# A change to a kernel

A Trainium2 kernel in Tile. Each change is traced through the code before it is run; then its result is given, and at the end why.

## The inputs

From the reference program:

~~~python
D_MODEL = 1024
BATCH = 1
SEQ = 2048
DEPTH = 1
GRID_W = 64
CTX_LEN = 256
SSD_HEAD_DIM = 64
D_SSD = D_MODEL
SSD_HEADS = D_SSD // SSD_HEAD_DIM
D_STATE = 128
D_CONV = 5
CHUNK = 128
D_POOL = D_MODEL
POOL_WINDOWS = (2, 4, 8, 16)
N_POOL_GROUPS = len(POOL_WINDOWS)
POOL_GROUP_DIM = D_POOL // N_POOL_GROUPS
D_MIX = D_SSD + D_POOL
D_XBC = D_SSD + 2 * D_STATE
D_IN_PROJ = D_SSD + D_XBC + 2 * SSD_HEADS + D_POOL
D_FF = ((8 * D_MODEL // 3 + 255) // 256) * 256
DEEPNORM_ALPHA = (2 * DEPTH) ** 0.25
DEEPNORM_BETA = (8 * DEPTH) ** -0.25
LN_EPS = 1e-5
kernel_name = 'hybrid_ssd_pool_deepnorm_dit_block'
_first_inputs = setup_inputs
_narrow_inputs = setup_inputs
~~~

The reference program's inputs, by name, type and shape:

~~~text
x: float32 [1, 2048, 1024]
c: float32 [1, 1024]
ctx: float32 [1, 256, 1024]
c_ctx: float32 [1024]
emb_ln_g: float32 [1024]
emb_ln_b: float32 [1024]
w_ada: float32 [1, 1024, 6144]
b_ada: float32 [1, 6144]
in_proj: float32 [1, 1024, 3360]
conv_w: float32 [1, 5, 1280]
conv_b: float32 [1, 1280]
dt_bias: float32 [1, 2, 16]
a_log: float32 [1, 2, 16]
d_skip: float32 [1, 16]
ssd_norm_g: float32 [1, 1024]
pool_w: float32 [1, 4, 256, 256]
pool_scale: float32 [1, 1024]
w_out: float32 [1, 2048, 1024]
ln1_g: float32 [1, 1024]
ln1_b: float32 [1, 1024]
w_gate: float32 [1, 1024, 2816]
w_up: float32 [1, 1024, 2816]
w_down: float32 [1, 2816, 1024]
ln2_g: float32 [1, 1024]
ln2_b: float32 [1, 1024]
~~~

## The kernel

This version passes the check below. Parts that the changes do not touch are left out, as marked.

~~~python
import math
from contextlib import ExitStack
import concourse.bass as bass
import concourse.tile as tile
from concourse import mybir
from concourse._compat import with_exitstack
F32 = mybir.dt.float32
F32R = mybir.dt.float32r
I32 = mybir.dt.int32
AF = mybir.ActivationFunctionType
ALU = mybir.AluOpType
P = 128
D = 1024
KB = D // P
T = 2048
NCH = T // P
TC = 256
NCC = TC // P
H = 16
HD = 64
DFF = 2816
NFF = DFF // P
EPS = 1e-5
ALPHA = 2.0 ** 0.25
O_X, O_B, O_C, O_DT, O_U = 1024, 2048, 2176, 2304, 2336
WINDOWS = (2, 4, 8, 16)
ROWS, COLS = 32, 64
C_L = 6 * P + 4 * 96
C_R = C_L + 2 * P
@with_exitstack
def hybrid_block_kernel(ctx: ExitStack, tc: tile.TileContext, a: dict, out: bass.AP, dbg=None):
    nc = tc.nc
    mult, add, sub, amin = ALU.mult, ALU.add, ALU.subtract, ALU.min
    dram = ctx.enter_context(tc.tile_pool(name="dram", bufs=1, space=bass.MemoryType.DRAM))
    cst = ctx.enter_context(tc.tile_pool(name="cst", bufs=1))
    small = ctx.enter_context(tc.tile_pool(name="small", bufs=2))
    def psum(n, *bufs):
        psm = ExitStack()
        return [psm] + [psm.enter_context(tc.tile_pool(name=f"{m}{n}", bufs=b, space=bass.MemoryType.PSUM, reuse_waits="tile"))
                        for m, b in zip(("pmm", "ptr", "pss"), bufs)]
    psm, pmm, ptr, pss = psum(0, 4, 2, 2)
    def pool(name, side="left"):
        return tc.tile_pool(name=name, bufs=1, side=side, reuse_waits="tile")
    def ps_mm():
        return pmm.tile([P, 512], F32, tag="mm", name="mm")
    def ps_tr():
        return ptr.tile([P, 512], F32, tag="tr", name="tr")
    def ps_ss():
        return pss.tile([P, 512], F32, tag="ss", name="ss")
    def load(dst, src):
        nc.sync.dma_start(dst, src)
    def store(dst, src):
        nc.scalar.dma_start(dst, src)
    def f32(ap):
        return ap.bitcast(F32)
    def mm(ps, lhsT, rhs, start, stop):
        nc.tensor.matmul(ps, lhsT=lhsT, rhs=rhs, start=start, stop=stop)
    def mm3(ps, lh, ll, rh, rl, nk, tick=None):
        for k in range(nk):
            mm(ps, lh(k), rh(k), k == 0, False)
            mm(ps, lh(k), rl(k), False, False)
            mm(ps, ll(k), rh(k), False, k == nk - 1)
            if tick is not None:
                tick(k)
    def rsqrt(v, n, tag):
        r = small.tile([P, n], F32, tag=tag + "r", name=tag + "r")
        nc.gpsimd.tensor_tensor(out=r, in0=v, in1=mhalf[:, 0:n], op=ALU.pow)
        return r
    def ln_stats(x, st, mv):
        nc.vector.bn_stats(out=st[:, 0, :], in_=x[:, 0:512])
        nc.vector.bn_stats(out=st[:, 1, :], in_=x[:, 512:1024])
        nc.vector.bn_aggr(out=mv, in_=st)
    mhalf = cst.tile([P, 2], F32, name="mhalf")
    nc.gpsimd.memset(mhalf, -0.5)
    cvec = small.tile([P, 2, 8], F32, tag="cvec", name="cvec", bufs=1)
    store(cvec[:, 0, :], a["c"].rearrange("o (p k) -> p (o k)", p=P))
    store(cvec[:, 1, :], a["c_ctx"].rearrange("(p k) -> p k", p=P))
    sil = cst.tile([P, 8, 32], F32, name="sil")
    nc.gpsimd.memset(sil, 0.0)
    nc.scalar.activation(out=sil[:, :, 0:2], in_=cvec.rearrange("p r k -> p k r"), func=AF.Silu)
    con = cst.tile([P, 2 * P], F32, name="con")
    tri = cst.tile([P, 4 * P], F32, name="tri")
# ... lines 83 to 85 left out
    ident, m_one = con[:, 0:P], con[:, P:2 * P]
    m_ui, m_li, m_us, m_ls = (tri[:, i * P:(i + 1) * P] for i in range(4))
    vr = ExitStack()
    vrow = vr.enter_context(pool("vr")).tile([P, P], F32, name="vrow")
# ... lines 90 to 97 left out
    vt = cst.tile([P, P], F32, name="vt")
# ... lines 99 to 102 left out
    v_embg, v_embb, v_l1g, v_l1b, v_psc, v_ng = (vt[:, 8 * i:8 * i + 8] for i in range(6))
    hv = cst.tile([P, 80], F32, name="hv")
# ... lines 105 to 108 left out
    aneg = cst.tile([P, 32], F32, name="aneg")
    nc.scalar.activation(out=aneg, in_=hv[:, 32:64], func=AF.Exp)
    nc.vector.tensor_scalar(out=aneg, in0=aneg, scalar1=-1.0, scalar2=None, op0=mult)
    xbc_d = dram.tile([T, D + P], F32, name="xbc_d")
    bt_d = dram.tile([P, T], F32, name="bt_d")
    ct_d = dram.tile([P, T], F32, name="ct_d")
    dp_d = dram.tile([D, T], F32, name="dp_d")
    sz_d = dram.tile([D, T], F32, name="sz_d")
    w_d = dram.tile([NCH, P, H * P], F32, name="w_d")
    base_d = dram.tile([T, D], F32, name="base_d")
    hb_d = dram.tile([NCH * P, D], F32, name="hb_d")
    rr_d = dram.tile([4, 3, NCH * H, 64], F32, name="rr_d")
    ll_d = dram.tile([NCH * H, 4, 4, 64], F32, name="ll_d")
    x1_d = dram.tile([T, D], F32, name="x1_d")
    y_d = dram.tile([2, 7, 512, 512], F32, name="y_d")
    hid_d = dram.tile([7, 2, DFF // 2, 512], F32, name="hid_d")
    tw_d = dram.tile([7, DFF // 2, 512], F32, name="tw_d")
    g_d = dram.tile([2, D], F32, name="g_d")
    w_ada = a["w_ada"].rearrange("o (p k) n -> p (o k) n", p=P)
    b_ada = a["b_ada"]
    class AdaRows:
        def __init__(self, g, wpool, kq, bufs):
            self.g, self.wpool = g, wpool
            self.src = wpool, kq, bufs
            self.ps, self.ws = None, []
            put = nc.gpsimd.dma_start if g == 0 else load
            self.brow = wpool.tile([P, 512], F32, tag="brow", name="brow", bufs=1)
            nc.gpsimd.memset(self.brow, 0.0)
            for q in range(4):
                c0 = g * 2048 + q * 512
                put(self.brow[32 * q:32 * q + 2, :], b_ada[:, c0:c0 + 512].rearrange("o n -> (o n)").partition_broadcast(2))
        def fetch(self, kk):
            wpool, kq, bufs = self.src
            for q in range(4):
                c0 = self.g * 2048 + q * 512
                w = wpool.tile([P, kq, 512], F32, tag="wada", name="wada", bufs=bufs)
                load(w, w_ada[:, kk:kk + kq, c0:c0 + 512])
                self.ws.append((kk, q, w))
        def step(self):
            if self.ps is None:
                self.ps = ps_mm()
            ws, self.ws = self.ws[:4], self.ws[4:]
            for k in range(ws[0][2].shape[1]):
                for kk, q, w in ws:
                    mm(self.ps[32 * q:32 * q + 32, :], sil[:, kk + k, :], w[:, k, :], kk + k == 0, kk + k == KB - 1)
        def rows(self):
            rows = self.wpool.tile([P, 512], F32, tag="rows", name="rows", bufs=1)
            nc.vector.tensor_tensor(out=rows, in0=self.ps, in1=self.brow, op=add)
            return rows
    def ada_cols(rows, q0, nq, dst):
        pt = ps_tr()
        for b in range(4):
            nc.tensor.transpose(pt[:, b * P:(b + 1) * P], rows[:, b * P:(b + 1) * P], ident)
        view = pt.rearrange("p (b q x) -> p b q x", b=4, q=4)
        for r in range(2):
            nc.vector.tensor_copy(dst[:, r].rearrange("p s (q b) -> p b (s q) ", b=4),
                                  view[:, :, q0:q0 + nq, r])
    mod2 = cst.tile([P, 2, 2, 8], F32, name="mod2")
    mod1 = cst.tile([P, 2, 2, 8], F32, name="mod1")
    modA = cst.tile([P, 2, 8], F32, name="modA")
    modB = cst.tile([P, 2, 8], F32, name="modB")
    stat = cst.tile([P, NCH, 2], F32, name="stat")
    coef_d = dram.tile([P, 3, NCH, 32], F32, name="coef_d")
    ctx_d = [dram.tile([P, NCC, n], F32, name=f"ctx_d{n}_{i}") for i, n in enumerate((D + P, 32, 32))]
    hf0 = dram.tile([P, D], F32, name="hf0")
    hb0 = dram.tile([P, D], F32, name="hb0")
    def ln_h(src, t0, r, tp, parts, o, keep):
        st = small.tile([P, 2, 2, 6], F32, tag="st", name="st")
        mv = small.tile([P, 2, 2], F32, tag="mv", name="mv")
        ve = small.tile([P, 2], F32, tag="ve", name="ve")
        xs = []
        for i in range(2):
            x = tp.tile([P, D], F32, tag="lnx", name="lnx", bufs=6)
# ... lines 182 to 190 left out
        nm = small.tile([P, 2], F32, tag="nm", name="nm")
# ... lines 192 to 200 left out
        HT, LT = parts()
        for k in range(KB):
# ... lines 203 to 205 left out
            h = tp.tile([P, 256], F32, tag="h32", name="h32", bufs=3)
# ... lines 207 to 215 left out
    def load_w(wp, c0, split=0):
        raw = wp.tile([P, KB, P], F32, tag="wraw", name="wraw", bufs=2)
        load(raw, in_proj[:, :, c0:c0 + P])
        wh = wp.tile([P, KB, P], F32R, tag="wh", name="wh", bufs=2)
        wl = wp.tile([P, KB, P], F32R, tag="wl", name="wl", bufs=2)
        nc.scalar.copy(wh, raw)
        if split:
            nc.vector.tensor_tensor(out=wl[:, 0:split], in0=raw[:, 0:split], in1=f32(wh[:, 0:split]), op=sub)
        nc.gpsimd.tensor_tensor(out=wl[:, split:], in0=raw[:, split:], in1=f32(wh[:, split:]), op=sub)
        return wh, wl
    def load_wdt(wp):
        raw = wp.tile([P, KB, 32], F32, tag="h32", name="dtraw", bufs=3)
        load(raw, in_proj[:, :, O_DT:O_DT + 32])
        wd = wp.tile([P, KB, 64], F32R, tag="wdt", name="wdt", bufs=1)
        nc.scalar.copy(wd[:, :, 0:32], raw)
        nc.vector.tensor_tensor(out=wd[:, :, 32:64], in0=raw, in1=f32(wd[:, :, 0:32]), op=sub)
        return wd
    def proj(w, HT, LT, n, tick=None):
        ps = ps_mm()
        wh, wl = w
        mm3(ps[:, 0:n], lambda k: wh[:, k, :], lambda k: wl[:, k, :], lambda k: HT[:, k, :], lambda k: LT[:, k, :], KB, tick)
        return ps
    def proj_dt(wd, HT, LT, nt, tp, dst, tick=None):
        n = nt * P
        ps = ps_mm()
# ... lines 241 to 245 left out
        d = tp.tile([P, 514], F32, tag="cv", name="dts", bufs=3)[0:64]
        nc.scalar.copy(d[:, 0:n], ps[0:64, 0:n])
        pt = ps_tr()
        for i in range(nt):
            nc.tensor.transpose(pt[:, i * 64:(i + 1) * 64], d[:, i * P:(i + 1) * P], ident[0:64, 0:64])
        dd = lnp.tile([P, 4, 64], F32, tag="h32", name="dtd", bufs=3)
        nc.scalar.copy(dd[:, 0:nt, :], pt[:, 0:nt * 64].rearrange("p (i x) -> p i x", x=64))
        nc.vector.tensor_tensor(out=dst, in0=dd[:, 0:nt, 0:32], in1=dd[:, 0:nt, 32:64], op=add)
    def atanh2(s, z, q):
        v = nc.vector
        v.tensor_tensor(out=q, in0=z, in1=z, op=mult)
        v.tensor_scalar(out=s, in0=q, scalar1=2.0 / 17.0, scalar2=None, op0=mult)
        for m in (15, 13, 11, 9, 7, 5, 3):
            v.scalar_tensor_tensor(out=s, in0=s, scalar=2.0 / m, in1=q, op0=add, op1=mult)
            if m in (13, 7):
                yield
        v.scalar_tensor_tensor(out=s, in0=s, scalar=2.0, in1=z, op0=add, op1=mult)
    def softplus(x, n, tp):
        e, z, q, s = (tp.tile([P, n, 32], F32, tag=tag, name=tag, bufs=1) for tag in ("spe", "spz", "spq", "sps"))
# ... lines 265 to 276 left out
    def ssd_coef(dt, n, tp, ac, ea, we, cd):
        dta = tp.tile([P, n, 32], F32, tag="dta", name="dta", bufs=1)
        nc.vector.tensor_tensor(out=dta[:, 0:n, :], in0=dt, in1=aneg.unsqueeze(1).broadcast_to([P, n, 32]), op=mult)
        def sums(mf, mb):
            ps = ps_ss()
            v = ps[:, 0:n * 32].rearrange("p (c h) -> p c h", h=32)
            for lo, m in ((0, mf), (16, mb)):
                mm(v[:, :, lo:lo + 16], m, dta[:, 0:n, lo:lo + 16], True, True)
            return v
        if ac is not None:
            v = sums(m_ui, m_li)
            nc.scalar.activation(out=ea, in_=v, func=AF.Exp)
            mid = tp.tile([P, 2, P], F32, name="mid")
# ... lines 290 to 297 left out
    def conv(dst, raw, n, blk):
        def w(d):
            c = 58 + d * 10 + blk
            return vt[:, c:c + 1]
        nc.gpsimd.tensor_scalar(out=dst, in0=raw[:, 0:n], scalar1=w(0), scalar2=vt[:, 48 + blk:49 + blk], op0=mult, op1=add)
        for d in range(1, 5):
            nc.vector.scalar_tensor_tensor(out=dst, in0=raw[:, d:d + n], scalar=w(d), in1=dst, op0=mult, op1=add)
        nc.scalar.activation(out=dst, in_=dst, func=AF.Silu)
    def heads(ap):
        return ap.rearrange("p (h d) -> p h d", d=HD)
    def bch(ap, n=H, m=HD):
        return ap.unsqueeze(2).broadcast_to([P, n, m])
    def add_state(hn, hp, dec, xw, bt):
        if hp is not None:
            nc.vector.tensor_tensor(out=heads(hn), in0=heads(hp), in1=bch(dec), op=mult)
        for g in range(2):
            ps = ps_ss()
            s = slice(g * 512, (g + 1) * 512)
            mm(ps, bt, xw[:, s], True, True)
            if hp is not None:
                nc.vector.tensor_tensor(out=hn[:, s], in0=hn[:, s], in1=ps, op=add)
            else:
                nc.vector.tensor_copy(hn[:, s], ps)
# ... lines 321 to 324 left out
    HT, LT = [], []
    def h_tiles(hp, i):
        HT.append(hp.tile([P, KB, 512], F32R, tag=f"H{i}", name=f"HT{i}"))
        LT.append(hp.tile([P, KB, 512], F32R, tag=f"L{i}", name=f"LT{i}"))
    h_tiles(hpa, 0)
    sw = ExitStack()
    wp = sw.enter_context(pool("wp", "right"))
# ... lines 332 to 334 left out
    dtv = cst.tile([P, NCH, 32], F32, name="dtv")
# ... lines 336 to 338 left out
    CH = cx.tile([P, KB, TC], F32R, name="CH")
    CL = cx.tile([P, KB, TC], F32R, name="CL")
# ... lines 341 to 358 left out
    xtc = cx.tile([P, NCC, D + P], F32, name="xtc")
    dtc = cx.tile([P, NCC, 32], F32, name="dtc")
    wec = cx.tile([P, NCC, 32], F32, name="wec")
    cdc = cx.tile([P, NCC, 32], F32, name="cdc")
# ... lines 363 to 368 left out
    def run_late(n):
        while len(late) > n:
            late.pop(0)()
# ... lines 372 to 374 left out
    def ln_gen(i):
        if Ahead.gens[i] is None:
            Ahead.gens[i] = ln_h(x_in, i * 256, 0, lnp, lambda: (HT[i // 2], LT[i // 2]), (i % 2) * 256, True)
        return Ahead.gens[i]
    def ln_step():
        if Ahead.at // 2 == len(HT) or Ahead.at == 8:
            return
        next(ln_gen(Ahead.at))
        Ahead.n += 1
        if Ahead.n in (1, 3) and Ahead.at < 6:
            next(ln_gen(Ahead.at + 2))
        if Ahead.n == KB:
            Ahead.at, Ahead.n = Ahead.at + 1, 0
    def need(i):
        while Ahead.at < i:
            ln_step()
    def tick(n, m=0):
        def f(k):
            if k % n == n - 1 and k >= m:
                ln_step()
        return f
# ... lines 396 to 418 left out
    def ctx_tok(cv, blk):
        pt = ps_tr()
        for i in range(NCC):
            nc.tensor.transpose(pt[:, i * P:(i + 1) * P], cv[:, i * P:(i + 1) * P], ident)
        nc.scalar.copy(xtc[:, :, blk * P:(blk + 1) * P], pt[:, 0:TC].rearrange("p (i x) -> p i x", x=P))
    def ctx_conv(ps, blk):
        raw = cx.tile([P, TC + 4], F32, tag="craw", name="craw", bufs=2)
        nc.gpsimd.memset(raw[:, 0:2], 0.0)
        nc.gpsimd.memset(raw[:, TC + 2:TC + 4], 0.0)
        nc.scalar.copy(raw[:, 2:TC + 2], ps[:, 0:TC])
        cv = cx.tile([P, TC], F32, tag="ccv", name="ccv", bufs=3)
        conv(cv, raw, TC, blk)
        late.append(lambda: ctx_tok(cv, blk))
        run_late(2)
    def ctx_block(blk, nxt):
        ps = proj(first.pop(), CH, CL, TC, tick(2))
        first.append(load_w(wp, O_X + nxt * P, 4))
        ctx_conv(ps, blk)
        ada_step()
# ... lines 438 to 441 left out
        for ps, (wh, wl) in zip(pf, ws):
# ... lines 443 to 466 left out
    def ctx_states():
        with pool("cz", "right") as cz:
            xtc = cz.tile([P, NCC, D + P], F32, name="xtc2")
            wec = cz.tile([P, NCC, 32], F32, name="wec2")
            cdc = cz.tile([P, NCC, 32], F32, name="cdc2")
            for i, t in enumerate((xtc, wec, cdc)):
                load(t, ctx_d[i])
            for dr, order, dst in ((0, (0, 1), hf0), (1, (1, 0), hb0)):
                hprev = None
                for c in order:
                    xw = cz.tile([P, D], F32, tag="cxw", name="cxw", bufs=1)
                    nc.vector.tensor_tensor(out=heads(xw), in0=heads(xtc[:, c, 0:D]), in1=bch(wec[:, c, dr * H:dr * H + H]), op=mult)
                    yield
                    hn = cz.tile([P, D], F32, tag="chs", name="chs", bufs=2)
# ... lines 481 to 487 left out
    def conv_main(st, s, ps, blk):
        cvp = cvq["p"]
        raw = cvp.tile([P, 518], F32, tag="raw", name="raw", bufs=cvq["raw"])
# ... lines 491 to 495 left out
        if s < 3:
            st["end"] = small.tile([P, 4], F32, tag="end", name="end", bufs=4)
# ... lines 498 to 500 left out
        cv = cvp.tile([P, 514], F32, tag="cv", name="cv", bufs=cvq["cv"])
# ... lines 502 to 509 left out
    def conv_tok(cv, s, j0, t0, blk):
        cvp = cvq["p"]
        tk = cvp.tile([P, 4, P], F32, tag="tk", name="tk", bufs=cvq["tk"])
        pt = ps_tr()
# ... lines 514 to 526 left out
        if s == 3:
            pe = ps_tr()
            nc.tensor.transpose(pe[0:2, 0:P], cv[:, 512:514], ident)
            te = cvp.tile([2, P], F32, tag="te", name="te", bufs=1)
# ... lines 531 to 554 left out
    class Scores:
        def __init__(self, kp):
            self.kp, self.n, self.bc, self.done = kp, 0, {}, []
            self.lt, self.rt = [], []
            con_ = kp.tile([P, 1024], F32, tag="e1", name="scon", bufs=3)
            load(con_, a["consts"][:, C_L:C_L + 1024])
            for b in range(3):
                self.lt.append(kp.tile([P, 2, 2 * P], F32R, name=f"slt{b}"))
                self.rt.append(kp.tile([P, 3, 2, 256], F32R, name=f"srt{b}"))
# ... lines 564 to 569 left out
            own = small.tile([P, 64], F32, tag="own", name="own", bufs=1)
# ... lines 571 to 575 left out
        def fetch_bc(self, c):
            if c >= NCH:
                return
            rows_c = slice(c * P, (c + 1) * P)
            bc = self.bc[c] = self.kp.tile([P, 2, P], F32, tag="bc", name="bc", bufs=2)
            load(bc[:, 0, :], bt_d[:, rows_c])
            load(bc[:, 1, :], ct_d[:, rows_c])
        def fetch(self, n):
            if n >= 2 * NCH:
                return
            lt, rt = f32(self.lt[n % 3]), f32(self.rt[n % 3])
            h = slice(8 * n, 8 * n + 8)
            load(lt[32:48], ll_d[h].rearrange("(g h) r b j -> (h r) g (b j)", g=2))
            load(rt[0:4].rearrange("r b g x -> r b (g x)"), rr_d[:, :, h].rearrange("r b h i -> r b (h i)"))
        def flush(self):
            for o, t in self.done:
                load(o, t)
            self.done = []
        def step(self):
# ... lines 595 to 597 left out
            if g0 == 0:
# ... lines 599 to 601 left out
                cb = self.cb = kp.tile([P, 2, 64], F32, tag="cb", name="cb", bufs=2)
# ... lines 603 to 608 left out
            e1 = kp.tile([P, 2, 2, 4, 64], F32, tag="e1", name="e1", bufs=3)
            lt, rt = self.lt[n % 3], self.rt[n % 3]
            e2 = kp.tile([P, 2, 4, 64], F32, tag="e2", name="e2", bufs=1)
# ... lines 612 to 615 left out
            for g in range(2):
# ... lines 617 to 621 left out
                nc.gpsimd.tensor_tensor(out=e1[:, g, 0], in0=e1[:, g, 0], in1=self.skip[g0 // 2][:, 4 * g:4 * g + 4], op=add)
            self.fetch(n + 2)
            wv = w_d[c].rearrange("j (g b x) -> j g b x", g=4, b=2)[:, g0:g0 + 2]
            ev = e1.rearrange("p g b h i -> p g b (h i)")
            self.done = [(wv[0:64], ev[0:64]), (wv[64:P, :, 1], ev[64:P, :, 0]), (wv[64:P, :, 0], ev[64:P, :, 1])]
    def log(out_, x, tp):
        e, m, z, q = (tp.tile([P, NCH, 32], F32, tag=t, name=t, bufs=1) for t in ("spe", "spz", "spq", "sps"))
# ... lines 629 to 642 left out
    def dt_stage():
        with pool("dtp", "right") as dtp:
            yield
            acum, eac, wend, cdec = (dtp.tile([P, NCH, 32], F32, name=n) for n in ("acum0", "eac0", "wend0", "cdec0"))
# ... lines 647 to 651 left out
            lnd = dtp.tile([P, NCH, 32], F32, tag="dta", name="lnd", bufs=1)
            yield from log(lnd, dtv, dtp)
            dirs = dtp.tile([P, 2, 2, NCH, H], F32, name="dirs")
# ... lines 655 to 659 left out
            for i in range(2):
                for d in range(2):
                    for half in range(2):
                        rows = slice(half * P, (half + 1) * P)
                        pt = ps_tr()
                        nc.tensor.transpose(pt[:, 0:P], dirs[:, i, d, 8 * half:8 * half + 8, :].rearrange("p c h -> p (c h)"), ident)
                        t = dtp.tile([P, 2, P], F32R, tag="dirt", name="dirt", bufs=2)
                        nc.scalar.copy(t[:, 0], pt[:, 0:P])
                        nc.vector.tensor_tensor(out=t[:, 1], in0=pt[:, 0:P], in1=f32(t[:, 0]), op=sub)
                        if i == 0:
                            neg = dtp.tile([P, 2, P], F32, tag="dirn", name="dirn", bufs=1)
# ... lines 671 to 679 left out
    def x_block(blk, between=None):
        w = load_w(wp, O_X + blk * P)
        st = {}
        for s in range(4):
            late.append(conv_main(st, s, proj(w, HT[s], LT[s], 512), blk))
            run_late(2)
            if between is not None:
                between()
    stage = dt_stage()
    next(stage)
    def dt_step():
        for _ in range(3):
            next(stage, None)
# ... lines 693 to 698 left out
    def state_step():
        turn[0] += 1
        if turn[0] % 4:
            next(states, None)
# ... lines 703 to 712 left out
    psct = pl.tile([P, 4 * 96], F32, name="psct")
    load(psct, a["consts"][:, 6 * P:C_L])
    psc = psct.rearrange("p (w x) -> p w x", w=4)
    def pool_block(u, w, ci):
# ... lines 717 to 719 left out
        V = nc.vector
        def buf():
            return pl.tile([P, 3072], F32, tag="T", name="T", bufs=2)
        def rowv(b):
            return b.rearrange("p (r c) -> p r c", c=COLS)
        def colv(b):
            return b[:, 0:ROWS * 80].rearrange("p (r c) -> p r c", c=80)
        def cp(dst, src):
            nc.gpsimd.tensor_scalar(out=dst, in0=src, scalar1=1.0, scalar2=0.0, op0=mult, op1=add)
        def tt(o, x, y):
            V.tensor_tensor(out=o, in0=x, in1=y, op=add)
# ... lines 731 to 735 left out
        else:
# ... lines 737 to 744 left out
            while k < w:
                b = buf()
                if 2 * k == w:
                    nxt = colv(b)
                    tt(nxt[:, 0:32, 8:72], cur[:, 8 - m:40 - m], cur[:, 8 - m + k:40 - m + k])
                else:
                    nxt = rowv(b)
                    n = 32 + 2 * m - 2 * k
                    tt(nxt[:, 8 - m:8 - m + n], cur[:, 8 - m:8 - m + n], cur[:, 8 - m + k:8 - m + k + n])
                cur = nxt
                k *= 2
        for lo, hi in ((0, m), (33 - m, 32)):
# ... lines 757 to 763 left out
        while k < w:
            b = buf()
            if 2 * k == w:
                nxt = rowv(b)[:, 0:32]
                tt(nxt, cur[:, :, 8 - m:72 - m], cur[:, :, 8 - m + k:72 - m + k])
            else:
                nxt = colv(b)
                n = 64 + 2 * m - 2 * k
                tt(nxt[:, :, 8 - m:8 - m + n], cur[:, :, 8 - m:8 - m + n], cur[:, :, 8 - m + k:8 - m + k + n])
            cur = nxt
            k *= 2
        for lo, hi in ((0, m), (65 - m, 64)):
            if lo < hi:
                nc.gpsimd.tensor_tensor(out=cur[:, :, lo:hi], in0=cur[:, :, lo:hi],
                                        in1=cs[:, lo:hi].unsqueeze(1).broadcast_to([P, ROWS, hi - lo]), op=mult)
        V.scalar_tensor_tensor(out=u3, in0=cur, scalar=1.0 / (w * w), in1=u3, op0=mult, op1=sub)
    for blk in range(7, -1, -1):
        w = load_w(wp, O_U + blk * P)
        u = pl.tile([P, T], F32, tag="u", name="u", bufs=2)
        for s in range(4):
# ... lines 784 to 787 left out
    su.close()
    w_out = a["w_out"].rearrange("o (k p) n -> p (o k) n", p=P)
    W2H, W2L = [], []
    gate = small.tile([P, 1], F32, tag="gate", name="gate", bufs=1)
    def pooled_weights(w2s):
        g1b = w2s.tile([P, D], F32, name="g1b")
        load(g1b, g_d[0, :].partition_broadcast(P))
        pw = w2s.tile([P, 8, 256], F32, name="pw")
        load(pw, a["pool_w"].rearrange("o g (b p) n -> p (o g b) n", p=P))
        yield
        for g in range(4):
            rh, rl = [], []
            for ob in range(2):
                raw = w2s.tile([P, D], F32, tag="w2raw", name="w2raw", bufs=2)
                load(raw, w_out[:, 8 + 2 * g + ob, :])
                nc.gpsimd.tensor_tensor(out=raw, in0=raw, in1=g1b, op=mult)
                h = w2s.tile([P, D], F32R, tag="w2rh", name="w2rh", bufs=2)
                l = w2s.tile([P, D], F32R, tag="w2rl", name="w2rl", bufs=2)
                nc.scalar.copy(h, raw)
                nc.vector.tensor_tensor(out=l, in0=raw, in1=f32(h), op=sub)
                rh.append(h)
                rl.append(l)
            if g == 2:
                nc.vector.tensor_copy(gate, f32(l)[:, 0:1])
            lh, ll = [], []
            for ob in range(2):
                pt = ps_tr()
                for ib in range(2):
                    nc.tensor.transpose(pt[:, ib * P:(ib + 1) * P], pw[:, 2 * g + ib, ob * P:(ob + 1) * P], ident)
                t = w2s.tile([P, 256], F32, tag="pwt", name="pwt", bufs=2)
                nc.vector.tensor_scalar(out=t, in0=pt[:, 0:256], scalar1=v_psc[:, 2 * g + ob:2 * g + ob + 1], scalar2=None, op0=mult)
                h = w2s.tile([P, 256], F32R, tag="pwh", name="pwh", bufs=2)
                l = w2s.tile([P, 256], F32R, tag="pwl", name="pwl", bufs=2)
                nc.scalar.copy(h, t)
                nc.vector.tensor_tensor(out=l, in0=t, in1=f32(h), op=sub)
                lh.append(h)
                ll.append(l)
            yield
            for ib in range(2):
                for nh in range(2):
                    ps = ps_mm()
                    n = slice(nh * 512, (nh + 1) * 512)
                    i = slice(ib * P, (ib + 1) * P)
                    mm3(ps, lambda k: lh[k][:, i], lambda k: ll[k][:, i], lambda k: rh[k][:, n], lambda k: rl[k][:, n], 2)
                    k2 = 2 * g + ib
                    nc.scalar.copy(W2H[k2][:, n], ps)
                    nc.vector.tensor_tensor(out=W2L[k2][:, n], in0=ps, in1=f32(W2H[k2][:, n]), op=sub)
                    yield
# ... lines 836 to 839 left out
    with pool("kz") as kz:
        sx = Scores(kp)
        def z_block(blk, w, s):
            ps = proj(w, HT[s], LT[s], 512)
            sz = kz.tile([P, 512], F32, tag="sz", name="sz", bufs=2)
            nc.scalar.copy(sz, ps)
            store(sz_d[blk * P:(blk + 1) * P, s * 512:(s + 1) * 512], sz)
        for blk in range(6):
            w = load_w(wp, blk * P)
            for s in range(4):
                for _ in range(1 + (blk < 2)):
# ... lines 851 to 854 left out
        kps.close()
        ws = [load_w(wp, blk * P) for blk in (6, 7)]
        w2p = ExitStack()
        w2 = pooled_weights(w2p.enter_context(pool("w2s", "right")))
        next(w2)
        next(w2)
        for s in range(4):
# ... lines 862 to 866 left out
            if s < 2:
                for i, t in enumerate((W2H, W2L)):
                    w = (hpa, hpc)[s].tile([P, 4, D], F32R, tag=f"{'HL'[i]}{s}", name=f"W2{'HL'[i]}{s}")
# ... lines 870 to 875 left out
    A2 = cst.tile([P, 8], F32, name="A2")
    B2 = cst.tile([P, 8], F32, name="B2")
# ... lines 878 to 882 left out
    coef = cfp.tile([P, 3, NCH, 32], F32, name="coef")
# ... lines 884 to 886 left out
    WyH = [wyp.tile([P, D], F32R, name=f"WyH{k}") for k in range(KB)]
    WyL = [wyp.tile([P, D], F32R, name=f"WyL{k}") for k in range(KB)]
# ... lines 889 to 894 left out
    ag, ab = (bp.tile([P, D], F32, name=n) for n in ("ag", "ab"))
    g1b = b3.tile([P, D], F32, name="g1b2")
    def after(t):
        nc.gpsimd.tensor_copy(t[:, 0:1], gate)
    for t in (ag, ab, g1b):
        after(t)
    load(g1b, g_d[0, :].partition_broadcast(P))
    load(ag, a["emb_ln_g"].partition_broadcast(P))
    load(ab, a["emb_ln_b"].partition_broadcast(P))
    nc.vector.tensor_scalar(out=ag, in0=ag, scalar1=ALPHA, scalar2=None, op0=mult)
    nc.vector.tensor_scalar(out=ab, in0=ab, scalar1=ALPHA, scalar2=None, op0=mult)
    hb = b3.tile([P, D], F32, tag="hb1", name="hb")
    after(hb)
    load(hb, hb0)
    def of(c):
        return b3 if c % 2 else bp
    def fetch_d(c):
        dl = []
        for q in range(2):
            dl.append(of(c).tile([P, 4, P], F32R, tag=f"dl{c % 2}", name="dl", bufs=2))
            load(f32(dl[q]), dp_d[q * 512:(q + 1) * 512, c * P:(c + 1) * P].rearrange("(k p) t -> p k t", p=P))
        return dl
    def fetch_t(c):
        if c == 0:
            return None
        xt = b3.tile([P, D + P], F32, tag=f"xt{c % 2}", name="xt")
        if c >= NCH - 2:
            after(xt)
        load(xt, xbc_d[c * P:(c + 1) * P, :])
        return xt
    def fetch_x(c):
        x = (b3 if c % 3 else bp).tile([P, D], F32, tag=f"bx{c % 3}", name="bx")
        if c >= NCH - 3:
            after(x)
        load(x, x_in[c * P:(c + 1) * P, :])
        return x
    def fetch_wy(k):
        raws = []
        for nh in range(2):
            raws.append(b3.tile([P, 512], F32, tag="wyraw", name="wyraw", bufs=2))
            if k == 0:
                after(raws[nh])
            load(raws[nh], w_out[:, k, nh * 512:(nh + 1) * 512])
        return raws
    def split(c, dl, xt, x):
        dh = []
        for q in range(2):
            dh.append(of(c).tile([P, 4, P], F32R, tag=f"dh{c % 2}", name="dh", bufs=2))
            nc.scalar.copy(dh[q], f32(dl[q]))
        for q in range(2):
            nc.vector.tensor_tensor(out=dl[q], in0=f32(dl[q]), in1=f32(dh[q]), op=sub)
        if c > 0:
            nc.gpsimd.tensor_tensor(out=heads(xt[:, 0:D]), in0=heads(xt[:, 0:D]), in1=bch(wend[:, c, H:2 * H]), op=mult)
        nc.scalar.activation(out=x, in_=x, func=AF.Identity, scale=stat[:, c, 1:2], bias=stat[:, c, 0:1])
        nc.gpsimd.tensor_tensor(out=x, in0=x, in1=ag, op=mult)
        nc.gpsimd.tensor_tensor(out=x, in0=x, in1=ab, op=add)
        return dh
# ... lines 952 to 954 left out
    got[last - 1] = fetch_d(last - 1), fetch_t(last - 1), fetch_x(last - 1)
    dh = split(last, *got[last])
    stored = None
    for c in range(last, -1, -1):
        rows_c = slice(c * P, (c + 1) * P)
        dl, xt, x = got.pop(c)
        nxt = split(c - 1, *got[c - 1]) if c else None
        if stored:
            store(*stored)
        for nh in range(2):
            n = slice(nh * 512, (nh + 1) * 512)
            ps = ps_mm()
            mm3(ps, lambda k: dh[k // 4][:, k % 4, :], lambda k: dl[k // 4][:, k % 4, :], lambda k: W2H[k][:, n], lambda k: W2L[k][:, n], KB)
            if nh == 0 and c:
                store(hb_d[rows_c, :], hb)
                hn = (b3 if c % 2 == 0 else sr).tile([P, D], F32, tag=f"hb{(c - 1) % 2}", name="hb")
# ... lines 971 to 981 left out
        if c % 2 == 1:
            k = (last - c) // 2
            for nh, raw in enumerate(wr):
                n = slice(nh * 512, (nh + 1) * 512)
                nc.vector.scalar_tensor_tensor(out=raw, in0=raw, scalar=v_ng[:, k:k + 1], in1=g1b[:, n], op0=mult, op1=mult)
                nc.scalar.copy(WyH[k][:, n], raw)
                nc.gpsimd.tensor_tensor(out=WyL[k][:, n], in0=raw, in1=f32(WyH[k][:, n]), op=sub)
        dh = nxt
        if c == 1:
            bo.close()
# ... lines 992 to 998 left out
    for n in "hl":
        so.tile([P, 2, 512], F32R, tag="y0" + n, name="y0" + n, bufs=2)
    hf = se.tile([P, D], F32, tag="hf", name="hf", bufs=2)
    load(hf, hf0)
    h2e = None
    def scan_in(c, hf):
        rows_c = slice(c * P, (c + 1) * P)
        sc = sq_ if c % 2 else se
        ctk = se.tile([P, P], F32, tag="ctk", name="ctk", bufs=2)
        load(ctk, ct_d[:, rows_c])
        xt = sc.tile([P, D + P], F32, tag=f"xt{c % 2}", name="xt")
        load(xt, xbc_d[rows_c, :])
        hb = hb_0
        if c:
            hb = (sq_ if c % 2 else sr).tile([P, D], F32, tag=f"hb{c % 2}", name="hbp")
            load(hb, hb_d[rows_c, :])
        wt = sc.tile([P, 4, 2, 4, 64], F32, tag=f"wt{c % 2}", name="wt")
        load(wt.rearrange("p g b h i -> p (g b h i)"), w_d[c])
        sz = sc.tile([P, KB, P], F32, tag=f"sz{c % 2}", name="sz")
        load(sz, sz_d[:, rows_c].rearrange("(k p) t -> p k t", p=P))
        nc.scalar.activation(out=sz, in_=sz, func=AF.Silu)
        t = sc.tile([P, D], F32, tag=f"tt{c % 2}", name="t")
        hn = None
        if c < NCH - 1:
            xw = t
            nc.gpsimd.tensor_tensor(out=heads(xw), in0=heads(xt[:, 0:D]), in1=bch(wend[:, c, 0:H]), op=mult)
            hn = se.tile([P, D], F32, tag="hf", name="hf", bufs=2)
            add_state(hn, hf, cdec[:, c, 0:H], xw, xt[:, D:D + P])
        for g in range(2):
# ... lines 1028 to 1032 left out
            t2 = se.tile([P, 512], F32, tag="t2", name="t2", bufs=2)
# ... lines 1034 to 1037 left out
    def scan_y(c, xt, wt, sz, t):
        yh = so.tile([P, KB, P], F32R, tag="yh", name="yh", bufs=2)
        yl = so.tile([P, KB, P], F32R, tag="yl", name="yl", bufs=2)
        y = so.tile([P, KB, P], F32, tag="y", name="y", bufs=1)
        for g in range(2):
            k = slice(4 * g, 4 * g + 4)
            pt = ps_tr()
            for q in range(4):
                pr = 4 * g + q
                nc.tensor.transpose(pt[:, q * P:(q + 1) * P], t[:, pr * P:(pr + 1) * P], ident)
            nc.scalar.copy(y[:, k, :].rearrange("p k t -> p (k t)"), pt)
            ps = ps_ss()
# ... lines 1050 to 1057 left out
            nc.scalar.copy(yh[:, k, :], y[:, k, :])
            nc.gpsimd.tensor_tensor(out=yl[:, k, :], in0=y[:, k, :], in1=f32(yh[:, k, :]), op=sub)
            nc.scalar.activation(out=y[:, k, :], in_=y[:, k, :], func=AF.Square)
        sq = sil.rearrange("p k x -> p (k x)")[:, c % 2 * P:c % 2 * P + P]
        nc.vector.tensor_reduce(out=sq, in_=y.rearrange("p k t -> p t k"), axis=mybir.AxisListType.X, op=add)
        return yh, yl, sq
    def out_proj(c, yh, yl, sq):
        rows_c = slice(c * P, (c + 1) * P)
        bs = so.tile([P, D], F32, tag=f"bs{c % 3}", name="bs")
        load(bs, base_d[rows_c, :])
        for nh in range(2):
            n = slice(nh * 512, (nh + 1) * 512)
            ps = ps_mm()
            mm3(ps, lambda k: yh[:, k, :], lambda k: yl[:, k, :], lambda k: WyH[k][:, n], lambda k: WyL[k][:, n], KB)
            if nh == 0:
                pq = ps_ss()
                mm(pq[:, 0:2], sq, m_one[:, 0:2], True, True)
                ve = small.tile([P, 1], F32, tag="ssq", name="ssq")
# ... lines 1076 to 1078 left out
        st = small.tile([P, 2, 6], F32, tag="st1", name="st1")
        mv = small.tile([P, 2], F32, tag="mv1", name="mv1")
        ve = small.tile([P, 1], F32, tag="ve1", name="ve1")
        ln_stats(bs, st, mv)
        nc.vector.tensor_scalar(out=ve, in0=mv[:, 1:2], scalar1=EPS, scalar2=None, op0=add)
        r = rsqrt(ve, 1, "r1")
        nc.vector.tensor_scalar(out=bs, in0=bs, scalar1=mv[:, 0:1], scalar2=r, op0=sub, op1=mult)
        store(x1_d[rows_c, :], bs)
        return bs
    def to_ffn(c, bs):
        nonlocal h2e
        h2 = so.tile([P, KB, P], F32, tag="h2", name="h2", bufs=2)
        for g in range(2):
            pt = ps_tr()
            for k in range(4):
                nc.tensor.transpose(pt[:, k * P:(k + 1) * P], bs[:, (4 * g + k) * P:(4 * g + k + 1) * P], ident)
            for k in range(4):
                kk = 4 * g + k
                nc.scalar.activation(out=h2[:, kk, :], in_=pt[:, k * P:(k + 1) * P], func=AF.Identity, bias=B2[:, kk:kk + 1], scale=A2[:, kk:kk + 1])
        half, o = c // 8, slice((c % 8) // 2 * P, (c % 8) // 2 * P + P)
        def put(op, src):
            store(y_d[half, op, :, o].rearrange("(k p) t -> p k t", p=P), src)
# ... lines 1101 to 1107 left out
        tt = (so.tile([P, 4, P], F32, tag="T", name="T"), y11, y12, y21)
        for i, (x, y) in enumerate(((y12, y11), (y22, tt[0]), (y22, y12), (y21, tt[1]))):
            nc.vector.tensor_tensor(out=tt[i], in0=x, in1=y, op=sub)
            put(3 + i, tt[i])
    bs = None
    hb_0 = hb
    hf, nxt = scan_in(0, hf)
    ys = scan_y(0, *nxt)
    hf, nxt = scan_in(1, hf)
    for c in range(NCH):
        if c + 1 < NCH:
            yn = scan_y(c + 1, *nxt)
        if c + 2 < NCH:
            hf, nxt = scan_in(c + 2, hf)
        elif c + 2 == NCH:
            sx.close()
# ... lines 1124 to 1138 left out
    def y_part(half, op, part, q):
        tag, bufs = place[half][f"{op}{part}"], 2
        p = so if tag in ("y0h", "y0l", "yh", "yl", "bs") else fm if tag in ("y1h", "y1l") else fr
        if tag == "bs":
            tag, bufs = f"bs{1 + q}", 1
        return p.tile([P, 2, 512], F32R, tag=tag, name=f"y{op}{part}", bufs=bufs)
    behind = []
    def queue_behind(ins, other):
        tc.add_manual_dep(ins.ins, other.ins.name, mybir.DependencyInfo(
            mybir.DependencyClass.NoSync, mybir.DependencyReason.DATA), reason="order")
    def y_operand(half, op):
        yh, yl = [], []
        for q in range(2):
            h, l = (y_part(half, op, part, q) for part in "hl")
            load(f32(l), y_d[half, op, q * 256:(q + 1) * 256, :].rearrange("(k p) t -> p k t", p=P))
            e = nc.gpsimd if half == 0 and op in (0, 1) else nc.vector
            ins = [nc.scalar.copy(h, f32(l)), e.tensor_tensor(out=l, in0=f32(l), in1=f32(h), op=sub)]
            if half:
                for i, b in zip(ins, behind):
# ... lines 1158 to 1164 left out
    NP = NCH // 2
# ... lines 1166 to 1168 left out
    def Y(half, op):
        if (half, op) not in ops:
            ops[half, op] = y_operand(half, op)
        return ops[half, op]
    def raw_weights(wsrc, j):
        rk = []
        for q in range(2):
            rk.append(fm.tile([P, 4, 2 * P], F32, tag="wraw", name="wraw", bufs=3))
            load(rk[q], wsrc[:, 4 * q:4 * q + 4, j * P:(j + 2) * P])
        return rk
# ... lines 1179 to 1185 left out
    if True:
        def x_split(src, i, p=None):
            nonlocal nx
            nx += 1
            p = p or (fm if nx % 10 < 6 else fr)
            x = p.tile([P, 2, 4, P], F32R, tag="x", name="x", bufs=6 if p is fm else 4)
            h, l = x[:, 0], x[:, 1]
            nc.scalar.copy(h, src)
            (nc.vector if i % 3 == 0 else nc.gpsimd).tensor_tensor(out=l, in0=src, in1=f32(h), op=sub)
            return h, l
        def product_(x, y):
            ps = ps_8() if ps_8 else ps_mm()
            mm3(ps, lambda k: x[0][:, k, :], lambda k: x[1][:, k, :], lambda k: y[0][k], lambda k: y[1][k], 4)
            return ps
        def ev():
            return fm.tile([P, 512], F32, tag="ev", name="ev", bufs=8)
        def plus(t, ps, o=None):
            o = t if o is None else o
            nc.vector.tensor_tensor(out=o, in0=t, in1=ps, op=add)
            return o
        NK = NFF // 2
        nw = nh = -1
        dp = None
        def load_wd(op, k):
            nonlocal nw
            nw += 1
            w = (dp1.tile([P, 2, 512], F32R, tag="wd", name="wd", bufs=12) if nw % 18 < 12
                 else dp.tile([P, 2, 512], F32R, tag="wd", name="wd", bufs=6))
            wh, wl = w[:, 0], w[:, 1]
            load(f32(wl), tw_d[op, k * P:(k + 1) * P, :])
            nc.scalar.copy(wh, f32(wl))
            nc.vector.tensor_tensor(out=wl, in0=f32(wl), in1=f32(wh), op=sub)
            return wh, wl
        def load_hid(op, pr):
            nonlocal nh
            hh, hl = [], []
            for lo, hi in ((0, 6), (6, 11)):
                nh += 1
                h = (dp1 if nh % 8 < 4 else dp).tile([P, 2, 6, P], F32R, tag="h", name="h", bufs=4)
# ... lines 1225 to 1232 left out
        def first_down():
            nonlocal dp1, hids, wd
            fx.close()
            dp1 = f2.enter_context(pool("dp1", "right"))
            hids = [load_hid(*todo.pop(0)) for _ in range(2)]
            wd = [load_wd(0, k) for k in range(NK)]
        def blocks(rk, Y, use, between, end=None, ahead=None):
            nonlocal mark
            cs = so.tile([P, 2, 4, P], F32, tag="y", name="cs", bufs=1)
            x11, x12, x21, x22 = rk[0][:, :, 0:P], rk[1][:, :, 0:P], rk[0][:, :, P:2 * P], rk[1][:, :, P:2 * P]
            def product(x, y):
                between()
                return product_(x, y)
            def comb(t, x, y, op, eng):
                eng.tensor_tensor(out=t, in0=x, in1=y, op=op)
                return t
# ... lines 1249 to 1285 left out
        g2b = so.tile([P, D], F32, tag="bs0", name="g2b")
        load(g2b, g_d[1, :].partition_broadcast(P))
        def down_operands():
            for k in range(NFF // 2):
                def put(op, src):
                    load(tw_d[op, k * P:(k + 1) * P, :], src)
                A = so.tile([P, 2, 512], F32, tag="h2", name="wdr", bufs=2)
                B = so.tile([P, 2, 512], F32, tag="h2", name="wdr", bufs=2)
# ... lines 1294 to 1318 left out
        for half in range(2):
            for j in range(0, NFF, 2):
                sg = {}
                last = half == 1 and j == NFF - 2
                def use_gate(i, k, v):
                    nc.scalar.activation(out=v, in_=v, func=AF.Silu)
                    sg[i, k] = v
                def put(op, src):
                    store(hid_d[op, half, j // 2 * P:(j // 2 + 1) * P, :], src)
                def use_up(i, k, v):
# ... lines 1329 to 1332 left out
                    if (i, k) == (0, 1):
                        a11, a21, a22 = sg[0, 0], t, sg[1, 1]
                        s3 = so.tile([P, 512], F32, tag="T", name="hs")
# ... lines 1336 to 1339 left out
                        s2 = so.tile([P, 512], F32, tag="h2" if last else "T", name="hs", bufs=2 if last else 1)
# ... lines 1341 to 1343 left out
                    if (i, k) == (1, 0):
                        s4 = so.tile([P, 512], F32, tag="h2", name="hs", bufs=2) if last else sg["s2"]
                        nc.gpsimd.tensor_tensor(out=s4, in0=t, in1=sg["s2"], op=sub)
                        put(2, s4)
                for i, (w, use) in enumerate(((w_gate, use_gate), (w_up, use_up))):
# ... lines 1349 to 1353 left out
                    if first:
                        psm.close()
                        ps8 = ctx.enter_context(tc.tile_pool(name="ps8", bufs=8, space=bass.MemoryType.PSUM, reuse_waits="tile"))
                        def ps_8():
                            return ps8.tile([P, 512], F32, tag="b", name="b")
        f1.close()
    with pool("dacc") as dacc, pool("dp") as dp, f2:
        acc = [[dacc.tile([P, 512], F32, name=f"acc{p}_{i}") for i in range(4)] for p in range(NP)]
        V, G = nc.vector, nc.gpsimd
        sts = {}
        def half_stats(c, i, x):
            if c not in sts:
                sts[c] = dp.tile([P, 2, 6], F32, name=f"sts{c}")
            V.bn_stats(out=sts[c][:, i, :], in_=x)
        def residual(x, c, nh, x1=None):
            m = slice(nh * 512, (nh + 1) * 512)
            if x1 is None:
                x1 = dp.tile([P, 512], F32, tag="x1", name="x1", bufs=2)
            load(x1, x1_d[c * P:(c + 1) * P, m])
            G.tensor_tensor(out=x1, in0=x1, in1=bvec["ln1_g"][:, m], op=mult)
            G.tensor_tensor(out=x1, in0=x1, in1=bvec["ln1_b"][:, m], op=add)
            if x is not None:
                V.tensor_tensor(out=x, in0=x, in1=x1, op=add)
        def finish(c, h0, h1):
            mv = small.tile([P, 2], F32, tag="mv2", name="mv2")
            ve = small.tile([P, 1], F32, tag="ve2", name="ve2")
            nm = small.tile([P, 1], F32, tag="nm2", name="nm2")
# ... lines 1381 to 1402 left out
        def load_bvec(*names):
            for n in names:
                bvec[n] = dp.tile([P, D], F32, tag="bvec", name=n + "_t", bufs=2)
                load(bvec[n], a[n].rearrange("o n -> (o n)").partition_broadcast(P))
# ... lines 1407 to 1464 left out
_INS = ['x', 'c', 'ctx', 'c_ctx', 'emb_ln_g', 'emb_ln_b', 'w_ada', 'b_ada', 'in_proj', 'conv_w', 'conv_b',
        'dt_bias', 'a_log', 'd_skip', 'ssd_norm_g', 'pool_w', 'pool_scale', 'w_out', 'ln1_g', 'ln1_b',
        'w_gate', 'w_up', 'w_down', 'ln2_g', 'ln2_b']
def _consts():
# ... lines 1469 to 1482 left out
    lt[0:2], lt[2:4] = np.tile(own, 2), np.tile(~own, 2)
    kk = np.arange(64)[:, None]
    before, after = kk < q, kk > q
# ... lines 1486 to 1493 left out
def kernel(**inputs):
# ... lines 1495 to 1499 left out
    for name in _INS:
        v = np.ascontiguousarray(inputs[name])
        arrays[f"in_{name}"] = v
        args[name] = nc.dram_tensor(f"in_{name}", v.shape, mybir.dt.from_np(v.dtype), kind="ExternalInput").ap()
    arrays["in_consts"] = _consts()
    args["consts"] = nc.dram_tensor("in_consts", arrays["in_consts"].shape, F32, kind="ExternalInput").ap()
    o = nc.dram_tensor("out_0", (T, D), F32, kind="ExternalOutput").ap()
# ... lines 1507 to 1511 left out
~~~

## The check

Each version is built for the chip and then run in the instruction-level simulator with its race detector on. The run must end, and the outputs must be finite and agree with the reference within bounds. A version can fail by a data race, a semaphore race, a deadlock, NaN or inf, wrong values, a read of memory that it has not written, or a refusal by the build. The simulator fills memory that was never written with NaN and refuses most reads of bytes that still belong to an earlier tile. Tile gives a tile its slot at its first write; tiles of one tag take their slots in the order in which the code first writes them, while other ready work may be reordered; a deadlock over slots is found when the kernel is built.

## Change 1, to the kernel above

~~~diff
--- before.py
+++ after.py
@@ -792,28 +792,37 @@
     def pooled_weights(w2s):
         g1b = w2s.tile([P, D], F32, name="g1b")
         load(g1b, g_d[0, :].partition_broadcast(P))
-        pw = w2s.tile([P, 8, 256], F32, name="pw")
-        load(pw, a["pool_w"].rearrange("o g (b p) n -> p (o g b) n", p=P))
+        pool_w = a["pool_w"].rearrange("o g (b p) n -> p (o g) b n", p=P)
+        def fetch(g):
+            pw = w2s.tile([P, 2, 256], F32, tag="pw", name="pw", bufs=2)
+            load(pw, pool_w[:, g])
+            rl = []
+            for ob in range(2):
+                rl.append(w2s.tile([P, D], F32R, tag="w2rl", name="w2rl", bufs=4))
+                load(f32(rl[ob]), w_out[:, 8 + 2 * g + ob, :])
+            return pw, rl
+        def split(pw, rl):
+            rh = []
+            for ob in range(2):
+                raw, h = f32(rl[ob]), w2s.tile([P, D], F32R, tag="w2rh", name="w2rh", bufs=4)
+                nc.gpsimd.tensor_tensor(out=raw, in0=raw, in1=g1b, op=mult)
+                nc.scalar.copy(h, raw)
+                nc.vector.tensor_tensor(out=rl[ob], in0=raw, in1=f32(h), op=sub)
+                rh.append(h)
+            return pw, rh, rl
+        nxt = split(*fetch(0))
         yield
         for g in range(4):
-            rh, rl = [], []
-            for ob in range(2):
-                raw = w2s.tile([P, D], F32, tag="w2raw", name="w2raw", bufs=2)
-                load(raw, w_out[:, 8 + 2 * g + ob, :])
-                nc.gpsimd.tensor_tensor(out=raw, in0=raw, in1=g1b, op=mult)
-                h = w2s.tile([P, D], F32R, tag="w2rh", name="w2rh", bufs=2)
-                l = w2s.tile([P, D], F32R, tag="w2rl", name="w2rl", bufs=2)
-                nc.scalar.copy(h, raw)
-                nc.vector.tensor_tensor(out=l, in0=raw, in1=f32(h), op=sub)
-                rh.append(h)
-                rl.append(l)
+            pw, rh, rl = nxt
+            ahead = fetch(g + 1) if g < 3 else None
+            l = rl[1]
             if g == 2:
                 nc.vector.tensor_copy(gate, f32(l)[:, 0:1])
             lh, ll = [], []
             for ob in range(2):
                 pt = ps_tr()
                 for ib in range(2):
-                    nc.tensor.transpose(pt[:, ib * P:(ib + 1) * P], pw[:, 2 * g + ib, ob * P:(ob + 1) * P], ident)
+                    nc.tensor.transpose(pt[:, ib * P:(ib + 1) * P], pw[:, ib, ob * P:(ob + 1) * P], ident)
                 t = w2s.tile([P, 256], F32, tag="pwt", name="pwt", bufs=2)
                 nc.vector.tensor_scalar(out=t, in0=pt[:, 0:256], scalar1=v_psc[:, 2 * g + ob:2 * g + ob + 1], scalar2=None, op0=mult)
                 h = w2s.tile([P, 256], F32R, tag="pwh", name="pwh", bufs=2)
@@ -822,6 +831,7 @@
                 nc.vector.tensor_tensor(out=l, in0=t, in1=f32(h), op=sub)
                 lh.append(h)
                 ll.append(l)
+            nxt = split(*ahead) if ahead else None
             yield
             for ib in range(2):
                 for nh in range(2):
@@ -983,7 +993,7 @@
             k = (last - c) // 2
             for nh, raw in enumerate(wr):
                 n = slice(nh * 512, (nh + 1) * 512)
-                nc.vector.scalar_tensor_tensor(out=raw, in0=raw, scalar=v_ng[:, k:k + 1], in1=g1b[:, n], op0=mult, op1=mult)
+                tc.keep_in_program_order(nc.vector.scalar_tensor_tensor(out=raw, in0=raw, scalar=v_ng[:, k:k + 1], in1=g1b[:, n], op0=mult, op1=mult))
                 nc.scalar.copy(WyH[k][:, n], raw)
                 nc.gpsimd.tensor_tensor(out=WyL[k][:, n], in0=raw, in1=f32(WyH[k][:, n]), op=sub)
         dh = nxt
~~~

### Trace

1. The diff, hunk by hunk.
   - Hunk 1a: the whole-`pw` tile `[P, 8, 256]` becomes tag `pw`, `[P, 2, 256]`, bufs 2.
   - Hunk 1b: tag `w2raw` disappears. Tag `w2rl` goes from 2 to 4 buffers and receives the DMA directly. Tag `w2rh` goes from 2 to 4.
   - Hunk 1c: `fetch(0)` and `split` run before the first `yield`. Inside the loop `fetch(g + 1)` runs at the top, and its `split` runs just before the second `yield`.
   - Hunk 1d: `l = rl[1]` feeds `gate`. The transpose indexes `pw[:, ib, ...]`.
   - Hunk 2: `nxt = split(*ahead) if ahead else None` before the loop's yield.
   - Hunk 3: the vector instruction that scales `wyraw` is wrapped in `tc.keep_in_program_order(...)`.

2. Shapes of the new `pool_w` view. `"o g (b p) n -> p (o g) b n"` with p=128 on a `[1, 4, 256, 256]` input gives `[128, 4, 2, 256]`, and `pool_w[:, g]` is `[128, 2, 256]`, equal to the tile. The old index was `2 * g + ib` in the order (o g b). The new one takes g by slicing and `ib` as b, the same element. `w_out[:, 8 + 2 * g + ob, :]` is `[P, D]` as before, with g+1 at most 3, so row block 15 is the last. In bounds.

3. In-place split. `load(f32(rl[ob]), ...)` writes all 1024 columns. GpSimd then computes `raw = raw * g1b` on the same bytes, ScalarE copies raw to h, and VectorE writes `rl[ob] = raw - f32(h)`. Is the ScalarE read ahead of the VectorE overwrite? VectorE reads h, which ScalarE writes, so the subtraction cannot start before the copy is complete. Input and output coincide element for element, at one address. The Trainium skill warns about partial overlap of a single-source operation in 2-port modes; this is a two-source operation with exact overlap. All operands are SBUF, legal for GpSimd. The matmuls read `rh` and `rl` after F32R-typed writes by ScalarE and VectorE. The values equal the old h and l.

4. Does bitcasting hide the write from Tile? The views `f32(rl[ob])` and `rl[ob]` name one tile, and dependencies are tracked through the tile's access history. The same idiom stands at `tensor_tensor(out=dl[q], in0=f32(dl[q]), in1=f32(dh[q]), op=sub)`, with its DMA into `f32(dl[q])`.

5. Slots of `w2rl` and `w2rh`, numbered 0 to 3.
   - First `next`: group 0 in slots 0,1.
   - g=0: `fetch(1)` takes rl 2,3 and `split` takes rh 2,3. After the yield, four products read group 0.
   - g=1: `fetch(2)` wants rl 0,1. Their readers are the four `mm3` calls of g=0, already written in program order. `split(2)` wants rh 0,1 with the same readers.
   - g=2: `fetch(3)` takes 2,3, last read by g=1's products.
   - g=3: `ahead` is None and `nxt` becomes None; nothing reads it afterwards.
   No tile is needed while a fifth live one is demanded.

6. Slots of `pw`: g=0 in slot 0, g=1 in slot 1. `fetch(2)` at the top of g=1 reuses slot 0, whose last readers are g=0's four transposes. For g=3, slot 1 was last read by g=1's transposes, earlier in program order. No wait points forwards.

7. Python names. At the top of a trip `pw, rh, rl = nxt` are bound. `ahead` is unpacked only into the parameters of `split`, so the outer `pw`, `rh`, `rl` keep group g until the products. `l` and `h` are rebound by the `pwh`/`pwl` loop, but the `mm3` lambdas use `lh`, `ll`, `rh`, `rl` and run at once. The inner `split` is local to `pooled_weights`, so the later `split(c, dl, xt, x)` is a different name. `nxt = split(*ahead)` leaves the current group's lists alone.

8. `gate`. At g=2, `l = rl[1]` is group 2's second residual, written by `split` in trip g=1. Thus `nc.vector.tensor_copy(gate, f32(l)[:, 0:1])` reads written, finite bytes. The `after(t)` copies of `gate` go into column 0 of tiles that loads overwrite in full, so its value never reaches an output. Its dependency is now met no later in program order than before, and no new waiter is added to it.

9. Yield count. Before: 1 + 4 × (1 + 4) = 21. After: the same 21. The two `next(w2)` calls still stop before any write of `W2H`, so the first product still comes on the third `next`. The driver lines after that are left out, but no count they could rely on has moved.

10. Space. Old: g1b 4096 + pw 8192 + w2raw 8192 + w2rh 8192 + w2rl 8192 = 36864 bytes. New: 4096 + 4096 + 16384 + 16384 = 40960. The growth is 4096 bytes; pwt, pwh and pwl add 6144 to both, giving 47104. Beside it stand HT/LT at 8 × 16384 = 131072, `wp` at 24576, `kz` at 4096, and roughly 8 to 9 KB of constants and small tiles. The sum is near 215,800 bytes, above about 208 KiB. Is this a refusal?

11. That question is tested against the earlier phase of the passing kernel. With the same HT/LT, `wp` and `kz`, `Scores` holds e1 12288, e2 2048, slt 6144, srt 18432, bc 2048, cb 1024, and apparently two skip tiles of 2048, about 46080. That phase already sums to about 214,800 bytes and builds, so the 208 KiB figure cannot be the exact limit here. The setup in `kernel` that would fix it is left out. The new peak is about 1 KiB above this visible one, and hidden tiles of `kp` may cover that. The total cannot be formed exactly; a refusal remains a risk, not a finding.

12. Queues. Loads for group g+1 now sit earlier on the sync queue. `fetch(2)` waits for matmuls of g=0, which need only group 0 operands and PSUM slots. Those PSUM slots are freed by the copies into `W2H` and the subtractions into `W2L`, whose slots follow earlier `proj` reads of HT and LT. None of these needs the load behind `fetch(2)`. No cycle is seen.

13. Hunk 3. The wrapped instruction reads `wr`, `v_ng` and `g1b`, and its operands are unchanged. Pinning it to program order adds an order that the written program already has. The raw load, its slot release by the preceding trip's `WyL` subtraction, and the `after` copy for k=0 all come earlier in the text, so the added edge cannot close a loop with them. Whether the method exists is a matter of the builder that no printed line settles; it is called in the manner of other `tc` helpers.

14. Weighing. The riskiest new access is the DMA of group 2 into rl slots 0,1 while g=0's products might still read them. It is closed by the tile release waiting on those matmuls, which precede it. The remaining doubts are the 4096 bytes of growth and the builder method, and neither is shown to fail. The forecast is a pass, with a build refusal as the first alternative.

Verdict before the run: it passes the check (chance of passing: 72 in 100).

### Result

The version was refused by the build.

~~~text
ValueError: Not enough space for pool "w2s" with 46 kb per partition, max_allocated=0 in MemoryType.SB. There was 42.71875 kb per partition left
  Pool allocated at kernel.py:868
  line 1518, in kernel: hybrid_block_kernel(tc, args, o)
~~~

## Trying a fix

Steps 10 and 11 found this fault as a risk: their 47104 bytes are the message's 46 kb for "w2s", against 42.71875 kb left. At least 3.28125 kb must go. The doubled w2rl/w2rh slots carry the prefetch and stay; pwt and the second pw slot supply 4 kb.

~~~diff
--- before.py
+++ after.py
@@ -795,12 +795,12 @@
         pool_w = a["pool_w"].rearrange("o g (b p) n -> p (o g) b n", p=P)
         def fetch(g):
-            pw = w2s.tile([P, 2, 256], F32, tag="pw", name="pw", bufs=2)
-            load(pw, pool_w[:, g])
             rl = []
             for ob in range(2):
                 rl.append(w2s.tile([P, D], F32R, tag="w2rl", name="w2rl", bufs=4))
                 load(f32(rl[ob]), w_out[:, 8 + 2 * g + ob, :])
-            return pw, rl
-        def split(pw, rl):
+            return g, rl
+        def split(g, rl):
+            pw = w2s.tile([P, 2, 256], F32, tag="pw", name="pw", bufs=1)
+            load(pw, pool_w[:, g])
             rh = []
             for ob in range(2):
@@ -824,8 +824,8 @@
                 for ib in range(2):
                     nc.tensor.transpose(pt[:, ib * P:(ib + 1) * P], pw[:, ib, ob * P:(ob + 1) * P], ident)
-                t = w2s.tile([P, 256], F32, tag="pwt", name="pwt", bufs=2)
-                nc.vector.tensor_scalar(out=t, in0=pt[:, 0:256], scalar1=v_psc[:, 2 * g + ob:2 * g + ob + 1], scalar2=None, op0=mult)
                 h = w2s.tile([P, 256], F32R, tag="pwh", name="pwh", bufs=2)
                 l = w2s.tile([P, 256], F32R, tag="pwl", name="pwl", bufs=2)
+                t = f32(l)
+                nc.vector.tensor_scalar(out=t, in0=pt[:, 0:256], scalar1=v_psc[:, 2 * g + ob:2 * g + ob + 1], scalar2=None, op0=mult)
                 nc.scalar.copy(h, t)
                 nc.vector.tensor_tensor(out=l, in0=t, in1=f32(h), op=sub)
~~~

The pool becomes 4 + 2 + 16 + 16 + 4 = 42 kb, the size it had before the change. The pw load now follows the transposes that free its one slot, and pwl is split in place like w2rl. The first write of pwl waits only for earlier products. Hidden risks are tc.keep_in_program_order, which no printed line confirms, and the altered overlaps with later pools. A pass is more likely than not. Chance of passing: 77 in 100.

The patched version was refused by the build.

~~~text
DOES NOT COMPILE: [INTERNAL_ERROR] [NCC_INLA001] Unhandled exception with message: === BIR verification failed ===
Reason: Instruction output is consumed by FP32r matmult I-6808 but is not rounded to FP32r
Instruction: I-6619
Opcode: DMACopy
Instruction Source: (DMACopy: I-6619)Source Kernel "kernel:"File "kernel.py",line 51
Output index: 0
Argument AP:
Access Pattern: [[1024,128],[1,1024]]
Offset: 0
Memory Location: {w2rl_6618}@SB<0,165856>(128x4096)#Internal DebugInfo: <w2rl_6618||[128, 1024]>
[cut]
~~~

### A second try, on top of the first

The space refusal is gone; it hid a second fault. The verifier reports that DMACopy I-6619 writes w2rl_6618 and that FP32r matmult I-6808 consumes it unrounded. The writer is load(f32(rl[ob]), w_out[...]) of the change, although VectorE later overwrites the whole tile. Steps 3 and 4 took the idiom as safe from dl, whose source is the internal dp_d; w_out is an external input, likely what differs. The GpSimd product in the same tile, and the first try's F32 write through f32(l) into pwl, carry the same slip. Raw values need F32 tiles again, and only rounded writes may reach w2rh, w2rl, pwh and pwl. Four slots each for w2rh and w2rl no longer fit beside w2raw, so fetch and scaling stay ahead while the split follows the products.

~~~diff
--- before.py
+++ after.py
@@ -795,24 +795,29 @@
         pool_w = a["pool_w"].rearrange("o g (b p) n -> p (o g) b n", p=P)
         def fetch(g):
-            rl = []
+            pw = w2s.tile([P, 2, 256], F32, tag="pw", name="pw", bufs=2)
+            load(pw, pool_w[:, g])
+            raws = []
             for ob in range(2):
-                rl.append(w2s.tile([P, D], F32R, tag="w2rl", name="w2rl", bufs=4))
-                load(f32(rl[ob]), w_out[:, 8 + 2 * g + ob, :])
-            return g, rl
-        def split(g, rl):
-            pw = w2s.tile([P, 2, 256], F32, tag="pw", name="pw", bufs=1)
-            load(pw, pool_w[:, g])
-            rh = []
-            for ob in range(2):
-                raw, h = f32(rl[ob]), w2s.tile([P, D], F32R, tag="w2rh", name="w2rh", bufs=4)
+                raws.append(w2s.tile([P, D], F32, tag="w2raw", name="w2raw", bufs=2))
+                load(raws[ob], w_out[:, 8 + 2 * g + ob, :])
+            return pw, raws
+        def scaled(pw, raws):
+            for raw in raws:
                 nc.gpsimd.tensor_tensor(out=raw, in0=raw, in1=g1b, op=mult)
+            return pw, raws
+        def split(pw, raws):
+            rh, rl = [], []
+            for raw in raws:
+                h = w2s.tile([P, D], F32R, tag="w2rh", name="w2rh", bufs=2)
+                l = w2s.tile([P, D], F32R, tag="w2rl", name="w2rl", bufs=2)
                 nc.scalar.copy(h, raw)
-                nc.vector.tensor_tensor(out=rl[ob], in0=raw, in1=f32(h), op=sub)
+                nc.vector.tensor_tensor(out=l, in0=raw, in1=f32(h), op=sub)
                 rh.append(h)
+                rl.append(l)
             return pw, rh, rl
-        nxt = split(*fetch(0))
+        nxt = scaled(*fetch(0))
         yield
         for g in range(4):
-            pw, rh, rl = nxt
+            pw, rh, rl = split(*nxt)
             ahead = fetch(g + 1) if g < 3 else None
             l = rl[1]
@@ -824,13 +829,13 @@
                 for ib in range(2):
                     nc.tensor.transpose(pt[:, ib * P:(ib + 1) * P], pw[:, ib, ob * P:(ob + 1) * P], ident)
+                t = w2s.tile([P, 256], F32, tag="pwt", name="pwt", bufs=2)
+                nc.vector.tensor_scalar(out=t, in0=pt[:, 0:256], scalar1=v_psc[:, 2 * g + ob:2 * g + ob + 1], scalar2=None, op0=mult)
                 h = w2s.tile([P, 256], F32R, tag="pwh", name="pwh", bufs=2)
                 l = w2s.tile([P, 256], F32R, tag="pwl", name="pwl", bufs=2)
-                t = f32(l)
-                nc.vector.tensor_scalar(out=t, in0=pt[:, 0:256], scalar1=v_psc[:, 2 * g + ob:2 * g + ob + 1], scalar2=None, op0=mult)
                 nc.scalar.copy(h, t)
                 nc.vector.tensor_tensor(out=l, in0=t, in1=f32(h), op=sub)
                 lh.append(h)
                 ll.append(l)
-            nxt = split(*ahead) if ahead else None
+            nxt = scaled(*ahead) if ahead else None
             yield
             for ib in range(2):
~~~

Every F32R tile of the pool is again written only by rounding copies and subtractions, as in the passing kernel. The pool holds 4 + 4 + 8 + 8 + 8 + 6 = 38 kb, under 42.71875. Each raw slot is refilled after its split, and each rh or rl slot after the earlier products, so no wait points forwards. The yield count stays 21. The build got past tc.keep_in_program_order; a race or deadlock found later remains the risk. Chance of passing: 86 in 100.

The patched version passed the check.

The run confirms that 38 kb fits and that F32 staging tiles satisfy the verifier; the patched version was not run on a chip. The patch cures both faults for the check. It gives up splitting ahead of the products and the load straight into `w2rl`; fetch and scaling stay ahead. No run separates the GpSimd product or the `pwl` write, so "carry the same slip" is inference. A third `w2raw` slot would fit too, untested.

## Why change 1 failed

A pool needs, for each tag, its buffers times its tile size, and that total must fit what the open pools leave. The rule comes from the code and the first refusal. Before the change `w2s` held 43008 bytes and had 736 to spare.

The second rule comes from the verifier: a tile that an FP32r matmul consumes may not be written by an unrounded load of this kind, even if a later instruction overwrites it. Before the change, raw rows lay in F32 tiles of tag `w2raw`, and `w2rh` and `w2rl` received only F32R writes. The verifier accepts `dl`, loaded from `dp_d`, in the same kernel, so the refusal is not of every DMA into an F32R tile. That the external source `w_out` makes the difference fits both cases but was not tested alone. `w2rl` also differs from `dl` in the GpSimd product written between the load and the subtraction.

On a chip. The build refuses this version, so no program exists and nothing reaches a chip.

The trace in hindsight. Step 11 went wrong. It set the limit aside because the `Scores` phase seemed to reach about 214,800. That figure rests on "apparently two skip tiles of 2048" inside `kp`, whose allocation no printed line shows. The printed `Scores` tiles alone add up to 41984, which fits in the 43744 bytes that the message leaves. With the assumed skip tiles the sum is 46080, which would not fit, so the comparison was no evidence that the limit is higher.

Step 10's own figures carried the answer. Without `w2s` they give 168,696. Adding the old 43008 gives 211,704, below about 212,800, while adding 47104 goes over by about 3,000. The message implies about 169,100 in use if the limit is about 212,800, only about 400 bytes from that estimate. Step 14 weighed the growth as not shown to fail although the only printed limit was exceeded.

Steps 3 and 4 compared values and dependencies, and took the `dl` idiom as enough for a load into an F32R tile. They did not compare the sources: `dp_d` is a DRAM tile of the kernel, `w_out` an input. The patched version keeps the raw rows in F32 tiles and passes.

To carry over. When a change adds buffers to a pool that opens beside large live pools, add the pool's tags in bytes for both versions and set both totals against the stated limit. Do not discard that limit on the strength of another phase's sum that includes guessed tiles. When a load is moved into a tile that an FP32r matmul reads, check every writer of that tile, and compare the load's source and the writes that follow it with those of the idiom it copies.
